# A change to a kernel

A Trainium2 kernel in Tile. Each change is traced through the code before it is run; then its result is given, and at the end why.

## The inputs

From the reference program:

~~~python
D_MODEL = 1024
BATCH = 1
SEQ = 256
DEPTH = 1
DEC_BATCH = 1
DEC_SEQ = 1024
PAST_LEN = 128
RET_HEADS = 4
RET_DK = 256
RET_DV = 256
RET_QK_W = RET_HEADS * RET_DK
RET_V_W = RET_HEADS * RET_DV
RET_CHUNK = 128
ROPE_BASE = 10000.0
POOL_WINDOWS = (2, 4, 8, 16)
POOL_GROUPS = 4
POOL_GW = 256
POOL_W = POOL_GROUPS * POOL_GW
MEM_TOKENS = 256
MEM_HEADS = 4
MEM_HD = 256
MEM_W = MEM_HEADS * MEM_HD
N_BRANCH = 3
D_FF = 2816
CONV_W = 3
EPS = 1e-6
IN_SPLITS = (RET_QK_W, 2 * RET_QK_W, 2 * RET_QK_W + RET_V_W, 2 * RET_QK_W + 2 * RET_V_W,
             2 * RET_QK_W + 2 * RET_V_W + POOL_W, 2 * RET_QK_W + 2 * RET_V_W + POOL_W + MEM_W)
IN_COLS = 2 * RET_QK_W + 2 * RET_V_W + POOL_W + MEM_W + N_BRANCH * D_MODEL
kernel_name = "hybrid_retention_pool_memory_encoder"
_drawn_inputs = setup_inputs
def setup_inputs(seed: int = 0) -> dict:
    key = jax.random.key(seed)
    ks = jax.random.split(key, 26)
    f32 = jnp.float32
    def nrm(k, shape, scale):
        return jax.random.normal(k, shape, f32) * scale
    def gain(k, shape):
        return 1.0 + 0.05 * jax.random.normal(k, shape, f32)
    decay_base = jnp.log(2.0 ** (5.0 + jnp.arange(RET_HEADS, dtype=f32)) - 1.0)
    L = DEPTH
    return {
        "x_prompt": nrm(ks[0], (BATCH, SEQ, D_MODEL), 1.0),
        "x_sample": nrm(ks[1], (DEC_BATCH, DEC_SEQ, D_MODEL), 1.0),
        "mem_prompt": nrm(ks[2], (BATCH, MEM_TOKENS, D_MODEL), 1.0),
        "mem_sample": nrm(ks[3], (DEC_BATCH, MEM_TOKENS, D_MODEL), 1.0),
        "g_mix_pre": gain(ks[4], (L, D_MODEL)),
        "g_mix_post": gain(ks[5], (L, D_MODEL)),
        "g_mem": gain(ks[6], (L, D_MODEL)),
        "w_in": nrm(ks[7], (L, D_MODEL, IN_COLS), D_MODEL ** -0.5),
        "decay_fwd": decay_base[None, :] + 0.1 * jax.random.normal(ks[8], (L, RET_HEADS), f32),
        "decay_bwd": decay_base[None, :] + 0.1 * jax.random.normal(ks[9], (L, RET_HEADS), f32),
        "ret_gn": gain(ks[10], (L, RET_V_W)),
        "w_ret_out": nrm(ks[11], (L, RET_V_W, D_MODEL), RET_V_W ** -0.5),
        "pool_w": nrm(ks[12], (L, POOL_GROUPS, POOL_GW, POOL_GW), POOL_GW ** -0.5),
        "pool_scale": gain(ks[13], (L, POOL_W)),
        "w_pool_out": nrm(ks[14], (L, POOL_W, D_MODEL), POOL_W ** -0.5),
        "w_mem_kv": nrm(ks[15], (L, D_MODEL, 2 * MEM_W), D_MODEL ** -0.5),
        "w_mem_out": nrm(ks[16], (L, MEM_W, D_MODEL), MEM_W ** -0.5),
        "w_o": nrm(ks[17], (L, D_MODEL, D_MODEL), D_MODEL ** -0.5),
        "g_ffn_pre": gain(ks[18], (L, D_MODEL)),
        "g_ffn_post": gain(ks[19], (L, D_MODEL)),
        "w_up": nrm(ks[20], (L, D_MODEL, 2 * D_FF), D_MODEL ** -0.5),
        "conv_w": nrm(ks[21], (L, CONV_W, 2 * D_FF), CONV_W ** -0.5),
        "conv_b": nrm(ks[22], (L, 2 * D_FF), 0.02),
        "w_down": nrm(ks[23], (L, D_FF, D_MODEL), D_FF ** -0.5),
    }
def setup_inputs(seed=0):
    import zlib
    import numpy as np
    out = dict(_drawn_inputs(seed))
    spreads = {}
    factors = {'g_mem': 8.0, 'conv_b': 3.553, 'ret_gn': 8.0, 'pool_scale': 8.0}
    for name, (base, spread) in spreads.items():
        noise = np.random.default_rng([zlib.crc32(name.encode()), seed]).standard_normal(out[name].shape)
        drawn = base * np.exp(spread * noise) if base else spread * noise
        out[name] = __import__('jax').numpy.asarray(drawn.astype(out[name].dtype))
    for name, factor in factors.items():
        out[name] = (out[name] * factor).astype(out[name].dtype)
    return out
~~~

## The kernel

This version passes the check below. Parts that the changes do not touch are left out, as marked.

~~~python
from contextlib import ExitStack
import concourse.bass as bass
import concourse.tile as tile
from concourse import mybir
from concourse._compat import with_exitstack
from concourse.masks import make_identity
F32 = mybir.dt.float32
F32R = mybir.dt.float32r
I32 = mybir.dt.int32
AF = mybir.ActivationFunctionType
ALU = mybir.AluOpType
AX = mybir.AxisListType
PSUM = bass.MemoryType.PSUM
DRAM = bass.MemoryType.DRAM
P = 128
D = 1024
TP = 256
TS = 1024
T = TP + TS
KC = D // P
NT = T // P
H = 4
HD = 256
MEM = 256
TM = 2 * MEM
C = 256
NCH = T // C
DFF = 2816
NF = DFF // P
# ... lines 30 to 35 stand in the diff
SLOT = 2 * T
PK = {}
_o = 0
for _n, _w in (("g_mix_pre", KC), ("g_mem", KC), ("g_ffn_pre", KC), ("ret_gn", KC), ("pool_scale", KC),
               ("conv_w", 2 * NF * 3), ("conv_b", 2 * NF), ("decay_fwd", H), ("decay_bwd", H)):
    PK[_n] = (_o, _w)
    _o += _w
PK_W = _o
# ... lines 44 to 50 left out
class Weights:
    RAW, RING = 2, 4
    def __init__(self, nc, pool, srcs):
        self.nc, self.pool, self.srcs = nc, pool, srcs
        self.raw, self.hl = {}, {}
        self.n_load = self.n_split = self.n_taken = self.n_done = 0
        self.limit = self.load_limit = len(srcs)
    def load(self):
        if self.n_load < self.load_limit and self.n_load < self.n_split + self.RAW:
            t = self.pool.tile([P, 1024], F32, tag="wr", name="wr", bufs=self.RAW)
            self.nc.sync.dma_start(out=t, in_=self.srcs[self.n_load])
            self.raw[self.n_load] = t
            self.n_load += 1
    def split(self):
        if not self.can_split():
            return
        if self.n_split >= self.n_load:
            self.load()
        h = self.pool.tile([P, 1024], F32R, tag="wh", name="wh", bufs=self.RING)
        l = self.pool.tile([P, 1024], F32R, tag="wl", name="wl", bufs=self.RING)
        self.split_to(h[:], l[:])
        self.hl[self.n_split - 1] = (h, l)
    def split_to(self, h, l):
        r = self.raw.pop(self.n_split)
        self.nc.scalar.activation(h, r[:], AF.Copy)
        self.nc.vector.tensor_tensor(out=l, in0=r[:], in1=h.bitcast(F32), op=ALU.subtract)
        self.n_split += 1
        self.load()
    def tick(self):
        self.load()
        self.split()
    def take(self, n=1):
        self.n_done = self.n_taken
        while self.n_split < self.n_taken + n:
            self.split()
        out = [self.hl.pop(self.n_taken + i) for i in range(n)]
        self.n_taken += n
        while self.n_split < self.n_taken + 2 and self.can_split():
            self.split()
        return out
    def can_split(self):
        return self.n_split < min(self.limit, self.load_limit, self.n_done + self.RING)
@with_exitstack
def encoder(ctx: ExitStack, tc: tile.TileContext, a: dict):
    nc = tc.nc
    const = ctx.enter_context(tc.tile_pool(name="const", bufs=1))
    dram = ctx.enter_context(tc.tile_pool(name="scratch", bufs=1, space=DRAM))
    tiny = ctx.enter_context(tc.tile_pool(name="tiny", bufs=1))
    wpool = ctx.enter_context(tc.tile_pool(name="w", bufs=1, side="right"))
    big = ctx.enter_context(tc.tile_pool(name="big", bufs=1))
    ctx.enter_context(tc.manual_schedule())
    slots = {"n": 0, "bx": None}
    def slot(shape, dt=F32R):
        n = slots["n"]
        slots["n"] += 1
        pool, tag, bufs = (big, "b", 8) if n % 10 < 8 else (slots["bx"], "bx", 2)
# ... lines 107 to 112 left out
        if len(shape) > 1:
            v = v.rearrange(f"p ({' '.join(names)}) -> p {' '.join(names)}",
                            **{k: s for k, s in zip(names[1:], shape[1:])})
        return v
    def hilo(src, hi, lo, scale=None):
        if scale is None:
            nc.scalar.activation(hi, src, AF.Copy)
            nc.vector.tensor_tensor(out=lo, in0=src, in1=hi.bitcast(F32), op=ALU.subtract)
        else:
            nc.scalar.activation(hi, src, AF.Copy, scale=scale)
            nc.vector.scalar_tensor_tensor(out=lo, in0=src, scalar=scale, in1=hi.bitcast(F32),
                                           op0=ALU.mult, op1=ALU.subtract)
# ... lines 125 to 128 left out
    def rsqrt(pool, v, n, mul):
# ... lines 130 to 132 left out
        nc.vector.tensor_scalar(out=x, in0=v, scalar1=mul, scalar2=EPS, op0=ALU.mult, op1=ALU.add)
        nc.vector.tensor_scalar(out=y[:].bitcast(I32), in0=x[:].bitcast(I32), scalar1=1, scalar2=None,
                                op0=ALU.logical_shift_right)
        nc.vector.tensor_scalar(out=y[:].bitcast(I32), in0=y[:].bitcast(I32), scalar1=-1.0,
                                scalar2=float(0x5F3759DF), op0=ALU.mult, op1=ALU.add)
        for _ in range(3):
            nc.vector.tensor_tensor(out=t, in0=y[:], in1=y[:], op=ALU.mult)
            nc.vector.scalar_tensor_tensor(out=t, in0=t[:], scalar=-0.5, in1=x[:], op0=ALU.mult, op1=ALU.mult)
            nc.vector.scalar_tensor_tensor(out=y, in0=t[:], scalar=1.5, in1=y[:], op0=ALU.add, op1=ALU.mult)
        return y
    def rsqrt_act(pool, v, between=None):
# ... lines 144 to 152 left out
        nc.vector.scalar_tensor_tensor(out=y, in0=t[:], scalar=1.5, in1=y[:], op0=ALU.add, op1=ALU.mult)
        return y
    w_in = a["w_in"]
    srcs = [a["w_kv"][i] for i in range(16)]
# ... lines 157 to 178 left out
    for _ in range(2):
        srcs += [a["w_down"][i] for i in range(NF)]
    ws = Weights(nc, wpool, srcs)
    wo_at = up_at - KC
    ws.limit = wo_at
# ... lines 184 to 190 left out
    def col(name, i=0, n=1):
        o, _ = PK[name]
        return pk[:, o + i:o + i + n]
# ... lines 194 to 203 left out
    om_d = [dram.tile([P, 2, T], F32, name=f"omd{h}") for h in range(H)]
# ... lines 205 to 208 left out
    h2_d = dram.tile([P, KC, T], F32, name="h2d")
    fg_d = [dram.tile([P, T], F32, name=f"fgd{i}") for i in range(NF)]
    bg = []
    def sums():
        lag = 2
        def stage(i, q):
            u, v = (a["w_up"][n].rearrange("p (a b) -> p a b", b=512) for n in (q, NF + q))
            both = lambda x: x.unsqueeze(1).to_broadcast([P, 2, 512])
            s12, s34 = s12_d[q], s34_d[q]
# ... lines 218 to 235 left out
    def tick(step=True):
# ... lines 237 to 261 left out
    def mmb(*shape):
        return bank(ps_mm, shape, "mm", "mm")
# ... lines 264 to 286 left out
    def load_x(src, n=D, eng=nc.gpsimd):
# ... lines 288 to 303 left out
    def x_stats():
# ... lines 305 to 314 left out
        xrs = rsqrt(s0, xss[:], NT, 1.0 / D)
        for c in range(4):
            rs[c] = load_x(a["xT"][:, c, :], T)
        yield
        yield
        xrb = s0.tile([P, T], F32, name="xrb")
        for o, n in GROUPS:
# ... lines 322 to 326 left out
        def scale(c):
            if c < KC:
                nc.vector.tensor_tensor(out=rs[c], in0=rs[c][:], in1=xrb[:], op=ALU.mult)
        scale(0)
        for c in range(KC):
            scale(c + 1)
            r = rs.pop(c)
            s = slot([2, T])
            hilo(r[:], s[:, 0, :], s[:, 1, :], col("g_mix_pre", c))
            hT.append(s)
            if c + 4 < KC:
                rs[c + 4] = load_x(a["xT"][:, c + 4, :], T)
# ... lines 339 to 345 left out
    def decay_tables():
        d = col("decay_fwd", 0, 2 * H)
# ... lines 348 to 351 left out
        nc.vector.tensor_scalar(out=s, in0=u[:], scalar1=2.0, scalar2=None, op0=ALU.add)
# ... lines 353 to 355 left out
        nc.vector.tensor_scalar(out=r, in0=s2[:], scalar1=2.0 / 19, scalar2=2.0 / 17, op0=ALU.mult, op1=ALU.add)
        for k in range(7, -1, -1):
            nc.vector.tensor_tensor(out=r, in0=r[:], in1=s2[:], op=ALU.mult)
            nc.vector.tensor_scalar(out=r, in0=r[:], scalar1=2.0 / (2 * k + 1), scalar2=None, op0=ALU.add)
# ... lines 360 to 363 left out
        nc.scalar.activation(cdec, lg[:], AF.Exp, scale=float(C))
        for h in range(H):
            for dr in range(2):
                sc = lg[:, dr * H + h:dr * H + h + 1]
                nc.scalar.activation(qdec[:, dr, h, :], kcol("cmi" if dr else "ip1"), AF.Exp, scale=sc)
                nc.scalar.activation(kdec[:, dr, h, :], kcol("j" if dr else "cm1j"), AF.Exp, scale=sc)
# ... lines 370 to 374 left out
        for h in range(H):
            dt = dtab[:, h].rearrange("p a b -> p (a b)")
            nc.vector.tensor_scalar(out=dt, in0=rel[:, 0, :], scalar1=lg[:, h:h + 1], scalar2=None, op0=ALU.mult)
            nc.vector.scalar_tensor_tensor(out=dt, in0=rel[:, 1, :], scalar=lg[:, H + h:H + h + 1], in1=dt,
                                           op0=ALU.mult, op1=ALU.add)
# ... lines 380 to 383 left out
    bg.append(mem_stats())
    bg.append(x_stats())
    bg.append(decay_tables())
    with tc.tile_pool(name="st0", bufs=3) as stp:
        done = []
        for m in range(8):
            (wh, wl), = ws.take()
            b = (chb if m % 2 else mmb)(TM)
            for c in range(KC):
                mm3(b, wh[:, c * P:(c + 1) * P], wl[:, c * P:(c + 1) * P], memT[c][:, 0, :], memT[c][:, 1, :],
                    c == 0, c == KC - 1)
            done.append((m, b))
# ... lines 396 to 408 left out
        for h in range(H):
            w2 = ws.take(2)
            for j in range(2):
                b = mmb(2, HD)
                for i in range(2):
                    ts = slice((2 * j + i) * P, (2 * j + i + 1) * P)
                    for c in range(KC):
                        wh, wl = (w[:, (c % 4) * HD:(c % 4 + 1) * HD] for w in w2[c // 4])
                        mm3(b[:, i, :], memT[c][:, 0, ts], memT[c][:, 1, ts], wh, wl, c == 0, c == KC - 1)
                o = stp.tile([P, TM], F32, tag="st", name="st")
                for i in range(2):
                    nc.scalar.activation(o[:, i * HD:(i + 1) * HD], b[:, i, :], AF.Copy,
                                         scale=mrs[:, 2 * j + i:2 * j + i + 1])
                nc.gpsimd.dma_start(out=vm_d[h][:, 2 * j:2 * j + 2, :],
                                    in_=o[:].rearrange("p (a b) -> p a b", b=HD))
                tick()
    drain()
    p0.close()
    def fm_groups(wh, wl, src, groups=GROUPS):
        for o, n in groups:
            b = mmb(n)
            for c in range(KC):
# ... lines 431 to 443 stand in the diff
    mq_done = set()
    def mem_chain():
        jobs = [(h, j) for h in range(H) for j in range(NCH)]
        kraw, vraw, khl, vhl, qs, pr, pt = {}, {}, {}, {}, {}, {}, {}
        def load_k(h):
            kraw[h] = mp.tile([P, 2, TM], F32, tag="kraw", name="kraw")
            nc.sync.dma_start(out=kraw[h], in_=km_d[h][:])
# ... lines 451 to 453 left out
        def split_k(h):
            t = khl[h] = mp.tile([P, 2, 2, TM], F32R, tag="khl", name="khl")
            hilo(kraw.pop(h)[:], t[:, 0], t[:, 1])
            if h + 1 < H:
                load_k(h + 1)
        def split_v(h):
            t = vhl[h] = mp.tile([P, 2, 4, HD], F32R, tag="vhl", name="vhl")
            hilo(vraw.pop(h)[:], t[:, 0], t[:, 1])
            if h + 1 < H:
                load_v(h + 1)
        def split_q(n):
            h, j = jobs[n]
            t = qs[n] = mp.tile([P, 2, 2, C], F32R, tag="qhl", name="qhl", bufs=2)
            hilo(mq[h][:, :, j * C:(j + 1) * C], t[:, 0], t[:, 1])
        def scores(n):
            h, j = jobs[n]
            q, k, mo = qs.pop(n), khl[h], (MEM if j else 0)
            b = chb(2, MEM)
            for i in range(2):
                for d in range(2):
                    ts = slice(i * P, (i + 1) * P)
# ... lines 475 to 482 left out
            for i in range(2):
                nc.scalar.activation(e[:, i, :], b[:, i, :], AF.Exp, scale=HD ** -0.5, bias=mx[:, i:i + 1],
# ... lines 485 to 489 left out
        def transp(n):
            e = pr.pop(n)
# ... lines 492 to 496 left out
            hilo(b, t[:, 0], t[:, 1])
        def pv(n):
            h, j = jobs[n]
            t, v, mo = pt.pop(n), vhl[h], (2 if j else 0)
            b = chb(2, C)
            for d in range(2):
                ds = slice(d * P, (d + 1) * P)
# ... lines 504 to 507 left out
            nc.scalar.activation(o, b, AF.Copy)
            nc.gpsimd.dma_start(out=om_d[h][:, :, j * C:(j + 1) * C], in_=o[:])
        load_k(0)
        load_v(0)
        for _ in range(4):
# ... lines 513 to 515 left out
        while 0 not in mq:
# ... lines 517 to 521 left out
        while t < n + 2:
# ... lines 523 to 529 left out
            if t < n:
                scores(t)
                if t + 1 < n:
# ... lines 533 to 535 left out
                    while h not in mq:
                        yield
                    split_q(t + 1)
                    if j == NCH - 1:
                        mq_done.add(h)
            t += 1
            yield
    bg.append(mem_chain())
    summing[0] = sums()
    for h in range(H):
        while h >= 2 and h - 2 not in mq_done:
            tick()
        t = mp.tile([P, 2, T], F32, tag="mq", name="mq", bufs=2)
        for e in range(2):
            (wh, wl), = ws.take()
            for o, n, b in fm_groups(wh, wl, hT):
                nc.vector.tensor_copy(t[:, e, o:o + n], b)
                if e == 1 and o == GROUPS[-1][0]:
                    mq[h] = t
                tick()
    for h in range(H):
        w2 = ws.take(2)
        for j in range(NCH):
            b = mmb(2, HD)
            for i in range(2):
                ts = slice((2 * j + i) * P, (2 * j + i + 1) * P)
                for c in range(KC):
                    wh, wl = (w[:, (c % 4) * HD:(c % 4 + 1) * HD] for w in w2[c // 4])
# ... lines 564 to 575 left out
    def pool_chain():
        pieces = ((PAD, 0, TP), (PAD + TP + PAD, TP, TS))
        for g, w in enumerate(WINDOWS):
# ... lines 579 to 584 left out
            for c in range(2):
# ... lines 586 to 588 left out
                cur, lo, hi = x, PAD - 8, PW - PAD + 7
                step = 1
                while step < w:
# ... lines 592 to 596 left out
                    else:
                        k = step // 2
                        lo, hi = lo + k, hi - k
# ... lines 600 to 640 left out
        (wh, wl), = ws.take()
# ... lines 642 to 655 left out
        for (o, n, b1), (_, _, b2) in zip(fm_groups(*w2[0], hT), fm_groups(*w2[1], hT)):
# ... lines 657 to 675 left out
    def state_chain(sp):
# ... lines 677 to 679 left out
        def load(n):
            if n < len(jobs):
                h, c = jobs[n]
                kr[n] = sp.tile([P, 2, C], F32, tag="k1", name="k1", bufs=2)
                vr[n] = sp.tile([P, 2, HD], F32, tag="v1", name="v1", bufs=2)
                nc.sync.dma_start(out=kr[n], in_=k_d[h][:, c])
                nc.sync.dma_start(out=vr[n], in_=v_d[h][:, c])
# ... lines 687 to 701 left out
        def product(n):
            h, c = jobs[n]
            k, (drs, v) = kt.pop(n), vt.pop(n)
            lo, hi = drs[0], drs[-1] + 1
            bs = [chb(hi - lo, HD) for _ in range(2)]
            for d in range(2):
                ds = slice(d * P, (d + 1) * P)
                for i in range(2):
                    mm3(bs[d], k[:, 0, i, ds], k[:, 1, i, ds], v[:, 0, i, lo:hi, :], v[:, 1, i, lo:hi, :],
                        i == 0, i == 1)
            for dr in drs:
                cd = cdec[:, dr * H + h:dr * H + h + 1]
                s = sp.tile([P, 2, HD], F32, tag=f"sb{c}" if dr else "sf", name="s", bufs=1 if dr else 2)
                for d in range(2):
                    b = bs[d][:, dr - lo, :]
                    if dr or c == 1:
                        nc.scalar.activation(s[:, d, :], b, AF.Copy)
                    else:
                        nc.vector.scalar_tensor_tensor(out=s[:, d, :], in0=sf[h][:, d, :], scalar=cd, in1=b,
                                                       op0=ALU.mult, op1=ALU.add)
                if dr == 0:
                    sf[h] = s
                    nc.gpsimd.dma_start(out=st_d[h][:, c - 1], in_=s[:])
                else:
                    sb[c] = s
                    if c == NCH - 1:
                        nc.gpsimd.dma_start(out=st_d[h][:, 5], in_=s[:])
                        for c2 in (NCH - 2, NCH - 3):
                            nc.vector.scalar_tensor_tensor(out=sb[c2], in0=sb[c2 + 1][:], scalar=cd, in1=sb[c2][:],
                                                           op0=ALU.mult, op1=ALU.add)
                            nc.gpsimd.dma_start(out=st_d[h][:, 3 + c2 - 2], in_=sb[c2][:])
        load(0)
        load(1)
        for _ in range(4):
# ... lines 736 to 743 left out
    with tc.tile_pool(name="rgp", bufs=1) as rp:
# ... lines 745 to 756 left out
    def ret_chain(rp):
# ... lines 758 to 761 left out
        def load(n):
            if n >= len(jobs):
                return
            h, c = jobs[n]
            r = raw[n] = {}
            for nm, src in (("q", q_d[h][:, c]), ("k", k_d[h][:, c]), ("v", v_d[h][:, c])):
                r[nm] = rp.tile([P, 2, C], F32, tag=f"{nm}r", name="qkvr")
                nc.sync.dma_start(out=r[nm], in_=src)
            r["g"] = rp.tile([P, 2, C], F32, tag="gr", name="gr", bufs=3)
            nc.sync.dma_start(out=r["g"], in_=g_d[h][:, :, c * C:(c + 1) * C])
# ... lines 772 to 779 left out
        def split(n):
# ... lines 781 to 783 left out
            for nm in ("k", "q", "v"):
                q[nm] = rp.tile([P, 2, 2, C], F32R, tag=f"{nm}hl", name="qkvhl", bufs=1 if nm == "k" else 2)
                hilo(raw[n][nm][:], q[nm][:, 0], q[nm][:, 1])
        def scores(n):
# ... lines 788 to 790 left out
            for j in range(2):
                js = slice(j * P, (j + 1) * P)
# ... lines 793 to 797 left out
            hilo(s[:], t[:, 0], t[:, 1])
            if sides(c):
                u = sts[n] = rp.tile([P, 2, 2, 2, HD], F32R, tag="shl", name="shl")
                for dr in sides(c):
                    hilo(raw[n][dr][:], u[:, 0, :, dr, :], u[:, 1, :, dr, :])
        def output(n):
            h, c = jobs[n]
            q, v, t = qkv[n]["q"], qkv[n]["v"], st.pop(n)
            bi = chb(2, HD)
            for i in range(2):
                ts = slice(i * P, (i + 1) * P)
# ... lines 809 to 811 left out
            src = bi
            drs = sides(c)
            if drs:
                s = sts.pop(n)
                lo, hi = drs[0], drs[-1] + 1
                nc.scalar.activation(y, bi, AF.Copy)
                src = y
                for i in range(2):
                    ts = slice(i * P, (i + 1) * P)
                    b = chb(hi - lo, HD)
                    for d in range(2):
                        mm3(b, q[:, 0, d, ts], q[:, 1, d, ts], s[:, 0, d, lo:hi, :], s[:, 1, d, lo:hi, :],
                            d == 0, d == 1)
                    for dr in drs:
                        nc.vector.scalar_tensor_tensor(out=y[:, i, :], in0=b[:, dr - lo, :],
                                                       scalar=qdec[:, dr, h, i:i + 1], in1=y[:, i, :],
                                                       op0=ALU.mult, op1=ALU.add)
            bs = tiny.tile([P, 2, 6], F32, tag="bs", name="bs")
            ag = tiny.tile([P, 2, 2], F32, tag="ag", name="ag")
            for i in range(2):
                nc.vector.bn_stats(out=bs[:, i, :], in_=src[:, i, :])
                nc.vector.bn_aggr(out=ag[:, i, :], in_=bs[:, i, :])
            rs = rsqrt(tiny, ag[:, :, 1], 2, 1.0)
            for i in range(2):
                nc.vector.tensor_scalar(out=y[:, i, :], in0=src[:, i, :], scalar1=ag[:, i, 0:1],
                                        scalar2=rs[:, i:i + 1], op0=ALU.subtract, op1=ALU.mult)
        def transp(n):
            h, c = jobs[n]
            y = yn.pop(n)
# ... lines 841 to 845 left out
            nc.vector.tensor_tensor(out=o, in0=b, in1=raw.pop(n)["g"][:], op=ALU.mult)
            nc.gpsimd.dma_start(out=yr_d[h][:, :, c * C:(c + 1) * C], in_=o[:])
        load(0)
# ... lines 849 to 852 left out
        load(1)
        yield
        for n in range(len(jobs)):
# ... lines 856 to 862 left out
            load(n + 2)
# ... lines 864 to 866 left out
    def gate_unit(m, pool, step):
        (wh, wl), = ws.take()
        for o, n, b in fm_groups(wh, wl, hT):
            gate_out(m, pool, o, n, b)
            tick(step and (n == 512 or m == 0))
# ... lines 872 to 875 left out
    rs_ = ExitStack()
    rp = rs_.enter_context(tc.tile_pool(name="rtp", bufs=1))
    bg.append(ret_chain(rp))
    m = 0
    while bg:
        gate_unit(m, rp, True)
        m += 1
    rs_.close()
    ds.close()
    rights = ExitStack()
    slots["bx"] = rights.enter_context(tc.tile_pool(name="bx", bufs=1, side="right"))
    lp = rights.enter_context(tc.tile_pool(name="lhs", bufs=1, side="right"))
# ... lines 888 to 894 stand in the diff
        if n == 512:
            return op.tile([P, 512], F32, tag="h2s", name="h2s", bufs=2)
        return op.tile([P, 256], F32, tag="gate256", name="gate256")
    def load_branch(src, cs):
        out = []
        for c in cs:
            s = slot([2, T])
            for o in (0, T // 2):
                r = xtile()
                nc.sync.dma_start(out=r[:, 0:T // 2], in_=src[c // 2][:, c % 2, o:o + T // 2])
                hilo(r[:, 0:T // 2], s[:, 0, o:o + T // 2], s[:, 1, o:o + T // 2])
            out.append(s)
        return out
    def load_wo(n):
        out = []
        while ws.n_split < wo_at:
            ws.split()
        for _ in range(n):
            s = slot([2, D])
            if ws.n_split >= ws.n_load:
                ws.load()
            ws.split_to(s[:, 0, :], s[:, 1, :])
            out.append(s)
        return out
    def gain(src):
        t = op.tile([P, D], F32, tag="gpost", name="gpost")
        nc.sync.dma_start(out=t, in_=src.to_broadcast([P, D]))
        return t
    branches = ((2, om_d), (1, yp_d), (0, yr_d))
    for _ in summing[0]:
        pass
# ... lines 926 to 932 stand in the diff
    (wh, wl), = ws.take()
# ... lines 934 to 940 stand in the diff
        ws.tick()
    zs.close()
    ps_f = ctx.enter_context(tc.tile_pool(name="ps_f", bufs=2, space=PSUM))
    turn = [0]
    def role(r):
        return ps_f.tile([P, 512], F32, tag=r, name="f", bufs=2)
    def fbank():
        turn[0] += 1
        return role("abde"[turn[0] % 4])
    def mmb(n):
# ... lines 951 to 960 stand in the diff
        return gt
    for bi, (br, _) in enumerate(branches):
        bT = nxt
# ... lines 964 to 971 stand in the diff
                    else:
                        wo += load_wo(KC - 4)
                        late = list(zip(groups, gts))
                        groups = ()
                for (o, n, b), gt in zip(groups, gts):
# ... lines 977 to 986 stand in the diff
                if br:
                    nxt = load_branch(branches[bi + 1][1], range(2))
                else:
# ... lines 990 to 995 stand in the diff
    def finish(t, bs, x, bank):
        u = xtile()
        v = xtile()
        ss = tiny.tile([P, 3], F32, tag="ss", name="ss", bufs=2)
        for i in range(2):
            nc.vector.tensor_tensor(out=u[:, i * 512:(i + 1) * 512], in0=bs[i], in1=gpost[:, i * 512:(i + 1) * 512],
                                    op=ALU.mult)
            nc.scalar.activation(bs[i], bs[i], AF.Square, scale=D ** -0.5, accum_out=ss[:, i:i + 1])
        yield
        nc.vector.scalar_tensor_tensor(out=ss[:, 0:1], in0=ss[:, 0:1], scalar=EPS, in1=ss[:, 1:2],
                                       op0=ALU.add, op1=ALU.add)
        rs = rsqrt_act(tiny, ss[:, 0:1])
        yield
        nc.vector.scalar_tensor_tensor(out=x, in0=u[:], scalar=rs[:, 0:1], in1=x[:], op0=ALU.mult, op1=ALU.add)
        nc.gpsimd.dma_start(out=x2_d[t][:], in_=x[:])
        yield
        nc.scalar.activation(v, x[:], AF.Square, scale=D ** -0.5, accum_out=ss[:, 2:3])
        yield
        nc.vector.tensor_scalar(out=ss[:, 2:3], in0=ss[:, 2:3], scalar1=EPS, scalar2=None, op0=ALU.add)
        r2 = rsqrt_act(tiny, ss[:, 2:3])
        yield
        nc.vector.tensor_scalar(out=v, in0=x[:], scalar1=r2[:, 0:1], scalar2=None, op0=ALU.mult)
        yield
        yield
        for hf in range(2):
            b = bank().rearrange("p (a b) -> p a b", b=P)
# ... lines 1022 to 1027 stand in the diff
            nc.gpsimd.dma_start(out=h2_d[:, 4 * hf:4 * hf + 4, t * P:(t + 1) * P], in_=s[:])
            yield
    LA = 3
    tiles = list(range(TP // P, NT)) + list(range(TP // P))
    order = [(t, c) for t in tiles for c in range(KC)]
    lh = {}
    def acc_split(n):
# ... lines 1035 to 1041 stand in the diff
                next(g)
            except StopIteration:
                bg.remove(g)
    def late_merge(i):
        (o, n, b), gt = late[i]
        merge(0, KC - 1, o, n, b, gt)
    hmap = {}
    for nm, cs in (("B11", range(4)), ("B21", range(4)), ("T2", range(4)), ("T1", range(4)), ("T3", range(4)),
                   ("B22", range(4)), ("T4", range(4))):
# ... lines 1051 to 1053 left out
    def hterm(nm, c, w):
        i = hmap[nm, c, w]
        if i >= 40:
            return hslots[8][:, i - 40, :]
        return hslots[i // 5][:, (i % 5) * HS:(i % 5 + 1) * HS]
    def put(nm, c, src):
        hilo(src, hterm(nm, c, 0), hterm(nm, c, 1))
    early = {}
    def early_load(k):
        r = wpool.tile([P, 1024], F32, tag="wr", name="wr", bufs=Weights.RAW)
        early[k] = r[:].rearrange("p (a b) -> p a b", b=HS)
# ... lines 1065 to 1078 stand in the diff
        if sign > 0:
            nc.vector.tensor_tensor(out=o, in0=x, in1=y, op=ALU.subtract)
        else:
            nc.vector.scalar_tensor_tensor(out=o, in0=x, scalar=-1.0, in1=y, op0=ALU.mult, op1=ALU.subtract)
    late_merge(0)
    for n in range(LA):
        acc_split(n)
    for n, (t, c) in enumerate(order):
        i_t = n // KC
        if c == 0:
            bs = [fbank()[:] for _ in range(2)]
        acc_split(n + LA)
        l = lh.pop(n)
        for i in range(2):
            cs = slice(i * 512, (i + 1) * 512)
            mm3(bs[i], l[:, 0, :], l[:, 1, :], wo[c][:, 0, cs], wo[c][:, 1, cs], c == 0, c == KC - 1)
        step()
        if c == KC - 2:
            x = xtile()
            nc.sync.dma_start(out=x, in_=a["x"][t])
        if i_t == 0:
            if c in (0, 1):
                late_merge(c + 1)
            elif c in (2, 3):
                wo += load_wo(1)
            elif c == 4:
                ws.limit = len(srcs)
                ws.n_taken = ws.n_done = ws.n_split
# ... lines 1107 to 1158 stand in the diff
        nc.vector.scalar_tensor_tensor(out=z[:, 1:n], in0=src[:, 0:n - 1], scalar=col("conv_w", i),
                                       in1=z[:, 1:n], op0=ALU.mult, op1=ALU.add)
        yield
        nc.vector.scalar_tensor_tensor(out=z[:, 0:n - 1], in0=src[:, 1:n], scalar=col("conv_w", i + 2),
                                       in1=z[:, 0:n - 1], op0=ALU.mult, op1=ALU.add)
    def centre(z, src, u, m):
        nc.scalar.activation(z, src, AF.Identity, scale=col("conv_w", 3 * (u * NF + m) + 1),
                             bias=col("conv_b", u * NF + m))
    where = {nm: up_at + i for i, nm in enumerate(stream)}
    def unit(nm, q, k):
        h, l = ws.hl[where[nm, q]]
        cs = slice(k * 512, (k + 1) * 512)
        return h[:, cs], l[:, cs]
    def release(nm, q):
        ws.hl.pop(where[nm, q])
        ws.n_taken += 1
        ws.n_done += 1
    def product(b, w, nm, first, last, cs=range(4)):
        for c in cs:
            ks = slice(c * P, (c + 1) * P)
            for k, (x, y) in enumerate(((0, 0), (0, 1), (1, 0))):
                nc.tensor.matmul(b, w[x][:, ks], hterm(nm, c, y), start=first and c == k == 0,
                                 stop=last and c == 3 and k == 2, skip_group_check=True)
    def prompt(b, w, half):
        for c in range(4):
            ks = slice(c * P, (c + 1) * P)
            k = 4 * half + c
            mm3(b, w[0][:, ks], w[1][:, ks], h2p[:, k, 0, :], h2p[:, k, 1, :], k == 0, k == KC - 1)
    def snap(o, b):
        nc.scalar.activation(o, b, AF.Copy)
        return o
    def add(o, x, y):
        nc.vector.tensor_tensor(out=o, in0=x, in1=y, op=ALU.add)
    def minus(o, x, y):
        nc.vector.scalar_tensor_tensor(out=o, in0=x, scalar=-1.0, in1=y, op0=ALU.mult, op1=ALU.subtract)
    def half_tile():
# ... lines 1195 to 1205 stand in the diff
            d["e1"] = role("e")[:, 0:TP]
        prompt(d["e1"], unit("u0", q, half), half)
    def pr1_out(q):
        d = Q[q]
        z = d["pg"] = up.tile([P, TP], F32, tag="pg", name="pg", bufs=2)
        e = d.pop("e1")
        centre(z, e, 0, q)
        for _ in taps(z, e, TP, 3 * q):
            pass
        nc.scalar.activation(z, z[:], AF.Gelu_apprx_tanh)
    def c11(q):
        d = Q[q]
        d["ug"] = ugtile()
        add(d["ug"][:, LO], d.pop("b"), d.pop("s1"))
    def p2(q):
        d = Q[q]
        d["b"] = role("b")[:]
        product(d["b"], unit("u0", q, 1), "B21", True, True)
        c11(q)
        release("u0", q)
        ws.split()
    def pr2(q, half):
        d = Q[q]
        if half == 0:
            d["e2"] = role("e")[:, 0:TP]
        prompt(d["e2"], unit("a2", q, half), half)
    def pr2_out(q):
        d = Q[q]
        z = up.tile([P, TP], F32, tag="pv", name="pv", bufs=2)
        e = d.pop("e2")
        centre(z, e, 1, q)
        for _ in taps(z, e, TP, 3 * (NF + q)):
            pass
        g = d.pop("pg")
        nc.vector.tensor_tensor(out=g, in0=g[:], in1=z[:], op=ALU.mult)
        nc.gpsimd.dma_start(out=fg_d[q][:, 0:TP], in_=g[:])
    def conv_u(q):
        d = Q[q]
        d["zg"] = xtile()
        centre(d["zg"], d["ug"][:], 0, q)
        yield from taps(d["zg"], d["ug"], TS, 3 * q)
        nc.scalar.activation(d["zg"], d["zg"][:], AF.Gelu_apprx_tanh)
    def conv_v(q):
        d = Q[q]
        zv = op.tile([P, TS], F32, tag="gpost", name="zv")
        centre(zv, d["uv"][:], 1, q)
        yield
        yield from taps(zv, d["uv"], TS, 3 * (NF + q))
# ... lines 1254 to 1256 left out
        nc.gpsimd.dma_start(out=fg_d[q][:, TP:T], in_=zg[:])
        d.clear()
    def p4(q):
        d = Q[q]
        product(d["d"], unit("a2", q, 1), "T4", False, True)
        minus(d["uv"][:, LO], d["d"], d["u2"])
    gsl, first_g = {}, []
    halves = (0, 640)
    def g_load(hb, k):
        n = min(4, NF - 4 * k)
        t = big.tile([P, SLOT], F32, tag="b", name="b", bufs=8)
        for i in range(n):
# ... lines 1269 to 1313 stand in the diff
    add(u4, x5, d0["u2"])
    ws.split()
    pr1(1, 0)
    pr1(1, 1)
    d0["uv"] = xtile()
    minus(d0["uv"][:, HI], d0["d"], u4)
    c11(0)
    release("u0", 1)
    ws.split()
    release("s12", 0)
    ws.split()
    product(x5, unit("s34", 0, 1), "B22", False, True)
    add(d0["ug"][:, HI], x5, d0["u2"])
    release("s34", 0)
    ws.split()
    pr1_out(0)
    pr2(0, 0)
    pr2(0, 1)
    cu = conv_u(0)
    next(cu)
    p4(0)
    release("a2", 0)
    ws.split()
    for _ in cu:
        pass
    cv = conv_v(0)
    next(cv)
    pr2_out(0)
    c11(1)
    pr1_out(1)
    next(cv)
    for q in range(1, NF):
        d, more = Q[q], q + 1 < NF
        product(d["a"], unit("s12", q, 1), "T2", False, True)
        d["u2"] = snap(half_tile(), d["a"])
        next(cv)
        pr2(q, 0)
        next(cv, None)
        d["d"] = role("d")[:]
        product(d["d"], unit("s34", q, 0), "T3", True, True)
        if not more:
            for k in range(2):
                g = pair[:, k * 1280:(k + 1) * 1280].rearrange("p (a b) -> p a b", b=640)
                hilo(gsl[0, k], g[:, 0, :], g[:, 1, :])
                first_g.append(g)
        product(d["a"], unit("s12", q, 0), "T1", False, True)
        u4 = snap(half_tile(), d["a"])
        release("s12", q)
        ws.split()
        pr2(q, 1)
        d["uv"] = xtile()
        minus(d["uv"][:, HI], d["d"], u4)
        pr2_out(q)
        if more:
            p1(q + 1)
        if q + 2 == NF:
            g_load(0, 0)
        product(d["a"], unit("s34", q, 1), "B22", False, True)
        snap(d["ug"][:, HI], d["a"])
        release("s34", q)
# ... lines 1374 to 1376 left out
        if more:
            pr1(q + 1, 0)
# ... lines 1379 to 1384 left out
        if more:
            pr1(q + 1, 1)
# ... lines 1387 to 1392 left out
    for _ in cv:
        pass
    ups.close()
    hcs.close()
    fp = ctx.enter_context(tc.tile_pool(name="ffn", bufs=1, reuse_waits="tile"))
    gpost2 = []
    def last_half(i, hf, b, res, ss):
        j = op.tile([P, 512], F32, tag="h2s", name="junk", bufs=2)
        nc.scalar.activation(j, b, AF.Square, scale=D ** -0.5, accum_out=ss[:, hf, i:i + 1])
    def last_gain(i, hf, b, res):
        cs = slice(hf * 512, (hf + 1) * 512)
        nc.vector.tensor_tensor(out=res[i][:, cs], in0=b, in1=gpost2[0][:, cs], op=ALU.mult)
    def close_tile(t, res, rs, x):
        for h in range(2):
            cs = slice(h * 512, (h + 1) * 512)
            nc.vector.scalar_tensor_tensor(out=res[:, cs], in0=res[:, cs], scalar=rs, in1=x[:, cs],
                                           op0=ALU.mult, op1=ALU.add)
            (nc.sync if h == 0 else nc.scalar if t == NT - 1 else nc.gpsimd).dma_start(out=a["out"][t][:, cs], in_=res[:, cs])
    def load_x2(t):
        x = xtile()
        nc.sync.dma_start(out=x, in_=x2_d[t][:])
        return x
    def close_first(res, ss):
        yield
        nc.vector.tensor_tensor(out=ss[:, 0, :], in0=ss[:, 0, :], in1=ss[:, 1, :], op=ALU.add)
# ... lines 1418 to 1420 left out
        for i in range(5):
            if i < 4:
                xs[i + 1] = load_x2(i + 1)
            close_tile(i, res[i], rs[:, i:i + 1], xs.pop(i))
# ... lines 1425 to 1427 left out
    for hb in range(2):
        gls = {}
        last = 2 * NF - (8 if hb else 0)
        def g_split(n):
# ... lines 1432 to 1440 left out
            hilo(gsl[hb, n % NF], g[:, 0, :], g[:, 1, :])
            gls[n] = g
        if hb == 0:
            gls.update(enumerate(first_g))
# ... lines 1445 to 1447 left out
        if hb == 0:
            gpost2.append(gain(a["g_ffn_post"]))
        ss = fp.tile([P, P], F32, tag="fss", name="fss", bufs=2)[:, 0:10].rearrange("p (a b) -> p a b", b=5)
        res = [fp.tile([P, D], F32, tag=f"res{i}", name="res") for i in range(5)]
        bs = [fbank()[:] for _ in range(5)]
        held = []
        def partial(i, n, w):
            k, gl = n % NF, gls[n]
            ts = slice(i * P, (i + 1) * P)
            cs = slice((k % 2) * 512, (k % 2 + 1) * 512)
            mm3(bs[i], gl[:, 0, ts], gl[:, 1, ts], w[0][:, cs], w[1][:, cs], k == 0, k == NF - 1)
        for n in range(2 * NF):
            if n == NF:
                for i in range(5):
                    last_half(i, 0, bs[i], res, ss)
                    last_gain(i, 0, bs[i], res)
                bs = [fbank()[:] for _ in range(5)]
# ... lines 1465 to 1508 left out
def _prepare(i, np):
# ... lines 1510 to 1521 left out
    up = _unit_fm(i["w_up"][0], np)
# ... lines 1523 to 1573 left out
~~~

## The check

Each version is built for the chip and then run in the instruction-level simulator with its race detector on. The run must end, and the outputs must be finite and agree with the reference within bounds. A version can fail by a data race, a semaphore race, a deadlock, NaN or inf, wrong values, a read of memory that it has not written, or a refusal by the build. The simulator fills memory that was never written with NaN and refuses most reads of bytes that still belong to an earlier tile. Tile gives a tile its slot at its first write; tiles of one tag take their slots in the order in which the code first writes them, while other ready work may be reordered; a deadlock over slots is found when the kernel is built.

## Change 1, to the kernel above

~~~diff
--- before.py
+++ after.py
@@ -30,6 +30,7 @@
 EPS = 1e-6
 WINDOWS = (2, 4, 8, 16)
 GROUPS = ((0, 512), (512, 512), (1024, 256))
+MERGED = ((TP, 512), (TP + 512, 512), (0, TP))
 PAD = 16
 PW = PAD + TP + PAD + TS + PAD
 PCOLS = PW - 2 * PAD
@@ -431,13 +432,13 @@
                 cs = slice(c * P, (c + 1) * P)
                 mm3(b, wh[:, cs], wl[:, cs], src[c][:, 0, o:o + n], src[c][:, 1, o:o + n], c == 0, c == KC - 1)
             yield o, n, b
-    def fm_kouter(wh, wl, src):
-        bs = [mmb(n) for _, n in GROUPS]
+    def fm_kouter(wh, wl, src, groups=GROUPS):
+        bs = [mmb(n) for _, n in groups]
         for c in range(KC):
             cs = slice(c * P, (c + 1) * P)
-            for (o, n), b in zip(GROUPS, bs):
+            for (o, n), b in zip(groups, bs):
                 mm3(b, wh[:, cs], wl[:, cs], src[c][:, 0, o:o + n], src[c][:, 1, o:o + n], c == 0, c == KC - 1)
-        return [(o, n, b) for (o, n), b in zip(GROUPS, bs)]
+        return [(o, n, b) for (o, n), b in zip(groups, bs)]
     pa = ExitStack()
     mp = pa.enter_context(tc.tile_pool(name="memp", bufs=1))
     mq = {}
@@ -888,7 +889,10 @@
     op = ctx.enter_context(tc.tile_pool(name="outp", bufs=1))
     accs = ExitStack()
     accp = accs.enter_context(tc.tile_pool(name="acc", bufs=1))
-    acc = [accp.tile([P, T], F32, name=f"acc{i}") for i in range(KC)]
+    acc_s = [accp.tile([P, TS], F32, name=f"acc{i}") for i in range(KC)]
+    acc_p = rights.enter_context(tc.tile_pool(name="accp", bufs=1, side="right")).tile([P, KC, TP], F32, name="accp")
+    def acc(c, o, n):
+        return acc_p[:, c, o:o + n] if o < TP else acc_s[c][:, o - TP:o - TP + n]
     def xtile():
         return op.tile([P, D], F32, tag="x", name="x", bufs=3)
     def stile(n):
@@ -926,7 +930,8 @@
     summing[0] = None
     nxt = load_branch(om_d, range(2))
     for c in range(2, KC):
-        nc.sync.dma_start(out=acc[c], in_=om_d[c // 2][:, c % 2, :])
+        for o, n in ((0, TP), (TP, TS)):
+            nc.sync.dma_start(out=acc(c, o, n), in_=om_d[c // 2][:, c % 2, o:o + n])
     while m < 23:
         gate_unit(m, None, False)
         m += 1
@@ -934,7 +939,8 @@
     groups = fm_kouter(wh, wl, hT)
     for c in range(2, KC):
         s = slot([2, T])
-        hilo(acc[c][:], s[:, 0, :], s[:, 1, :])
+        for o, n in ((0, TP), (TP, TS)):
+            hilo(acc(c, o, n), s[:, 0, o:o + n], s[:, 1, o:o + n])
         nxt.append(s)
     for o, n, b in groups:
         gate_out(23, None, o, n, b)
@@ -951,10 +957,10 @@
         return fbank()[:, 0:n]
     def merge(br, m, o, n, b, gt):
         if br == 2:
-            nc.vector.tensor_tensor(out=acc[m][:, o:o + n], in0=b, in1=gt[:, 0:n], op=ALU.mult)
+            nc.vector.tensor_tensor(out=acc(m, o, n), in0=b, in1=gt[:, 0:n], op=ALU.mult)
         else:
             nc.vector.tensor_tensor(out=gt[:, 0:n], in0=b, in1=gt[:, 0:n], op=ALU.mult)
-            nc.vector.tensor_tensor(out=acc[m][:, o:o + n], in0=acc[m][:, o:o + n], in1=gt[:, 0:n], op=ALU.add)
+            nc.vector.tensor_tensor(out=acc(m, o, n), in0=acc(m, o, n), in1=gt[:, 0:n], op=ALU.add)
     def load_gate(br, m, o, n):
         gt = stile(n)
         nc.sync.dma_start(out=gt[:, 0:n], in_=gate_d[br * 8 + m][:, o:o + n])
@@ -964,8 +970,8 @@
         for m in range(KC):
             (wh, wl), = ws.take()
             if m in (0, KC - 1):
-                gts = [load_gate(br, m, o, n) for o, n in GROUPS]
-                groups = fm_kouter(wh, wl, bT)
+                gts = [load_gate(br, m, o, n) for o, n in MERGED]
+                groups = fm_kouter(wh, wl, bT, MERGED)
                 if m:
                     if br:
                         nxt += load_branch(branches[bi + 1][1], range(2, KC))
@@ -977,10 +983,10 @@
                     merge(br, m, o, n, b, gt)
                     ws.tick()
             else:
-                gts = [load_gate(br, m, *GROUPS[0]), None, load_gate(br, m, *GROUPS[2])]
-                for i, (o, n, b) in enumerate(fm_groups(wh, wl, bT)):
+                gts = [load_gate(br, m, *MERGED[0]), None, load_gate(br, m, *MERGED[2])]
+                for i, (o, n, b) in enumerate(fm_groups(wh, wl, bT, MERGED)):
                     if i == 0:
-                        gts[1] = load_gate(br, m, *GROUPS[1])
+                        gts[1] = load_gate(br, m, *MERGED[1])
                     merge(br, m, o, n, b, gts[i])
                     ws.tick()
             if m == KC - 3:
@@ -990,6 +996,7 @@
                     wo = load_wo(2)
                     gpost = gain(a["g_mix_post"])
     HS = TS // 2
+    raws = []
     def big_tile(dt=F32R):
         return big.tile([P, SLOT], dt, tag="b", name="b", bufs=8)
     hslots = [big_tile() for _ in range(2)]
@@ -1022,6 +1029,13 @@
             for i in range(4):
                 c = 4 * hf + i
                 nc.tensor.transpose(b[:, i, :], v[:, c * P:(c + 1) * P], ident[:])
+            if t >= NT - 2:
+                o = t * P - TP
+                for i in range(4):
+                    c = 4 * hf + i
+                    nc.scalar.activation(raws[0][:, c, o:o + P], b[:, i, :], AF.Copy, scale=col("g_ffn_pre", c))
+                yield
+                continue
             s = op.tile([P, 4, P], F32, tag="h2s", name="h2s", bufs=2)
             for i in range(4):
                 nc.scalar.activation(s[:, i, :], b[:, i, :], AF.Copy, scale=col("g_ffn_pre", 4 * hf + i))
@@ -1035,7 +1049,7 @@
         if n < len(order):
             t, c = order[n]
             l = lh[n] = lp.tile([P, 2, P], F32R, tag="lh", name="lh", bufs=LA + 1)
-            hilo(acc[c][:, t * P:(t + 1) * P], l[:, 0, :], l[:, 1, :])
+            hilo(acc(c, t * P, P), l[:, 0, :], l[:, 1, :])
     def step():
         for g in list(bg):
             try:
@@ -1065,14 +1079,11 @@
         nc.sync.dma_start(out=early[k], in_=h2_d[:, 2 * k:2 * k + 2, TP:TP + HS])
     ups = ExitStack()
     up = None
-    h2r = {}
-    def h2_load(k, alloc):
-        r = h2r[k] = alloc()
-        if k < KC:
-            nc.sync.dma_start(out=r, in_=h2_d[:, k, TP:T])
-        else:
-            o = 4 * (k - KC)
-            nc.sync.dma_start(out=r[:].rearrange("p (a b) -> p a b", b=TP), in_=h2_d[:, o:o + 4, 0:TP])
+    trs = ExitStack()
+    def h2_prompt_load(k):
+        r = xtile()
+        nc.sync.dma_start(out=r[:].rearrange("p (a b) -> p a b", b=TP), in_=h2_d[:, 4 * k:4 * k + 4, 0:TP])
+        return r
     def ugtile():
         return up.tile([P, TS], F32, tag="ug", name="ug", bufs=2)
     def mix(o, x, y, sign=1.0):
@@ -1107,52 +1118,44 @@
                 ws.load_limit = ws.n_split + 4
         if i_t in (1, 2, 3, 4) and c == 2:
             ws.tick()
-        if (i_t, c) in ((5, 4), (5, 5), (7, 0), (7, 1)):
+        if (i_t, c) in ((5, 4), (5, 5)):
             early_load(len(early))
         if i_t == 6 and c % 2 == 0:
             put("B11", c // 2, early[c // 4][:, (c // 2) % 2, :])
+        k1, k2 = slice(0, 4), slice(4, 8)
+        if i_t == NT - 2 and c in (3, 5) or i_t == NT - 1 and c in (1, 2):
+            o = 0 if i_t == NT - 2 else 256
+            r1, r2, r4 = (raws[0][:, k, x + o:x + o + 256] for k, x in ((k1, 0), (k1, HS), (k2, HS)))
+            if c in (3, 1):
+                mix(r1, r1, r2)
+            else:
+                mix(r2, r4, r2)
         if i_t == NT - 1:
-            if 1 <= c <= 4:
-                put("B21", c - 1, early[2 + (c - 1) // 2][:, (c - 1) % 2, :])
             if c in (0, 1, 2, 3, 6, 7):
                 hslots.append(big_tile())
-            if c == 6:
-                mix(h2r[0][:, 0:HS], h2r[0][:, 0:HS], h2r[0][:, HS:])
-            if c == 7:
-                put("T1", 0, h2r[0][:, 0:HS])
+            if c in (3, 4):
+                for k in (0, 1) if c == 3 else (2, 3):
+                    put("B21", k, raws[0][:, 4 + k, 0:HS])
+            if c >= 5:
+                for k in ((0,), (1, 2), (3,))[c - 5]:
+                    put("T1", k, raws[0][:, k, 0:HS])
+            if c == 4:
+                ws.load_limit = len(srcs)
+                ws.load()
         if c == KC - 1:
             bg.append(finish(t, bs, x, (lambda: role("e")[:]) if i_t >= NT - 2 else (lambda: fbank()[:])))
-        if (i_t, c) == (NT - 1, KC - LA - 1):
+        if (i_t, c) == (NT - 3, KC - LA - 1):
             accs.close()
-            up = ups.enter_context(tc.tile_pool(name="up", bufs=1, reuse_waits="tile"))
-            h2p = up.tile([P, KC, 2, TP], F32R, name="h2p")
-            h2_load(0, ugtile)
-            h2_load(4, ugtile)
-            ws.load_limit = len(srcs)
-            ws.load()
+            raws.append(trs.enter_context(tc.tile_pool(name="raws", bufs=1, reuse_waits="tile")).tile(
+                [P, KC, TS], F32, name="raws"))
+            for k in range(KC):
+                nc.sync.dma_start(out=raws[0][:, k, 0:768], in_=h2_d[:, k, TP:TP + 768])
     rights.close()
     hcs = ExitStack()
     hc = hcs.enter_context(tc.tile_pool(name="hc", bufs=1, side="right", reuse_waits="tile"))
     hslots.append(hc.tile([P, 16, HS], F32R, name="hc"))
-    def terms(c):
-        lo, hi = slice(0, HS), slice(HS, TS)
-        r1, r2 = h2r.pop(c), h2r.pop(c + 4)
-        if c:
-            mix(r1[:, lo], r1[:, lo], r1[:, hi])
-            put("T1", c, r1[:, lo])
-            yield
-        mix(r1[:, hi], r2[:, hi], r1[:, hi])
-        put("B22", c, r2[:, hi])
-        yield
-        mix(r2[:, hi], r1[:, lo], r2[:, hi], -1.0)
-        put("T3", c, r1[:, hi])
-        yield
-        put("T2", c, r2[:, hi])
-        mix(r2[:, lo], r2[:, hi], r2[:, lo], -1.0)
-        yield
-        put("T4", c, r2[:, lo])
-    def prompt_terms(k):
-        r = h2r.pop(KC + k)[:].rearrange("p (a b) -> p a b", b=TP)
+    def prompt_terms(k, r):
+        r = r[:].rearrange("p (a b) -> p a b", b=TP)
         cs = slice(4 * k, 4 * k + 4)
         hilo(r, h2p[:, cs, 0, :], h2p[:, cs, 1, :])
     def taps(z, src, n, i):
@@ -1195,11 +1198,11 @@
         return op.tile([P, HS], F32, tag="h2s", name="u2", bufs=2)[:]
     Q = [{} for _ in range(NF)]
     LO, HI = slice(0, HS), slice(HS, TS)
-    def p1(q):
+    def p1(q, s1=None):
         d = Q[q]
         d["a"] = role("a")[:]
         product(d["a"], unit("u0", q, 0), "B11", True, True)
-        d["s1"] = snap(up.tile([P, HS], F32, tag="s1", name="s1", bufs=2)[:], d["a"])
+        d["s1"] = snap(up.tile([P, HS], F32, tag="s1", name="s1", bufs=2)[:] if s1 is None else s1, d["a"])
     def pr1(q, half):
         d = Q[q]
         if half == 0:
@@ -1269,45 +1272,50 @@
             v = t[:, i * 640:(i + 1) * 640]
             nc.sync.dma_start(out=v, in_=fg_d[4 * k + i][:, halves[hb]:halves[hb] + 640])
             gsl[hb, 4 * k + i] = v
-    def gptile():
-        return op.tile([P, TS], F32, tag="gpost", name="hr")
     step()
-    h2_load(1, gptile)
-    p1(0)
-    p1(1)
-    for _ in terms(0):
-        step()
-    step()
-    h2_load(5, xtile)
-    h2_load(2, xtile)
+    R = raws[0]
+    s1s = op.tile([P, TS], F32, tag="gpost", name="s1s")
+    p1(0, s1s[:, LO])
+    p1(1, s1s[:, HI])
     d0, d1 = Q[0], Q[1]
     d0["b"], d1["b"] = role("b")[:], role("b")[:]
     d0["d"], x5 = role("d")[:], role("d")[:]
-    for c in range(4):
-        one = range(c, c + 1)
-        product(d0["b"], unit("u0", 0, 1), "B21", c == 0, c == 3, one)
-        product(d1["b"], unit("u0", 1, 1), "B21", c == 0, c == 3, one)
-        product(d0["a"], unit("s12", 0, 1), "T2", False, c == 3, one)
-        product(x5, unit("s12", 0, 0), "T1", c == 0, c == 3, one)
-        product(d0["d"], unit("s34", 0, 0), "T3", c == 0, c == 3, one)
-        if c == 3:
-            break
-        while bg:
+    put("T3", 0, R[:, 0, HI])
+    put("T3", 1, R[:, 1, HI])
+    step()
+    put("T3", 2, R[:, 2, HI])
+    put("T3", 3, R[:, 3, HI])
+    step()
+    put("B22", 0, R[:, 4, HI])
+    put("B22", 1, R[:, 5, HI])
+    step()
+    put("B22", 2, R[:, 6, HI])
+    put("B22", 3, R[:, 7, HI])
+    step()
+    for k in range(4):
+        mix(R[:, 4 + k, HI], R[:, k, LO], R[:, 4 + k, HI], -1.0)
+        put("T2", k, R[:, 4 + k, HI])
+        if k == 1:
             step()
-        if c == 0:
-            h2_load(6, xtile)
-        for _ in terms(c + 1):
-            pass
-        if c == 0:
-            h2_load(KC, ugtile)
-            h2_load(KC + 1, ugtile)
-            h2_load(3, gptile)
-            h2_load(7, xtile)
-        elif c == 1:
-            for k in range(2):
-                prompt_terms(k)
-            pr1(0, 0)
-            pr1(0, 1)
+    step()
+    product(d0["b"], unit("u0", 0, 1), "B21", True, True)
+    product(d1["b"], unit("u0", 1, 1), "B21", True, True)
+    product(x5, unit("s12", 0, 0), "T1", True, True)
+    product(d0["d"], unit("s34", 0, 0), "T3", True, True)
+    while bg:
+        step()
+    product(d0["a"], unit("s12", 0, 1), "T2", False, True)
+    hr = [h2_prompt_load(k) for k in range(2)]
+    mix(R[:, 4:8, LO], R[:, 4:8, HI], R[:, 4:8, LO], -1.0)
+    for k in range(4):
+        put("T4", k, R[:, 4 + k, LO])
+    trs.close()
+    up = ups.enter_context(tc.tile_pool(name="up", bufs=1, reuse_waits="tile"))
+    h2p = up.tile([P, KC, 2, TP], F32R, name="h2p")
+    for k in range(2):
+        prompt_terms(k, hr[k])
+    pr1(0, 0)
+    pr1(0, 1)
     release("u0", 0)
     d0["u2"] = snap(half_tile(), d0["a"])
     u4 = half_tile()
~~~

### Trace

1. Hunks in order.
 - `MERGED` is (256,512), (768,512), (0,256).
 - `fm_kouter` takes groups.
 - `acc` becomes eight left tiles of 4 KiB plus `acc_p` of 8 KiB on the right, read through `acc(c, o, n)`.
 - The om_d loads and their hilo run in two pieces.
 - `merge` and `acc_split` use the new helper; gate loads use `MERGED`.
 - `raws` [P, 8, 1024] is added. `finish` writes tiles 8 and 9 into it and skips DRAM for them.
 - `h2_load` and `terms` are removed; `h2_prompt_load` is added.
 - Early loads drop to two, and in-place mixes run at i_t 8 and 9.
 - B21 and T1 puts read `raws`. The accs close moves to i_t 7, and `up` opens much later.
 - `p1` takes `s1`.
 - The opening of the up phase is rewritten with `s1s` in tag "gpost".

2. Merge coverage. MERGED covers 256..767, 768..1279 and 0..255, and none crosses TP=256, so each `acc(...)` call stays in one tile. Gate tiles still number two "h2s" and one "gate256". For late merges, `late[0]` covers tiles 2..5 and runs before the loop. The split for t=2, c=7 is made at n=4, after it. `late[1]` (tiles 6..9) and `late[2]` (tiles 0, 1) run at c=0 and c=1 of i_t 0, long before their tiles. No gap.

3. Closing accs. At i_t=7, c=4, n=60 and `acc_split(63)` is the last sample split (t=9, c=7). From n=64 the tiles are 0 and 1, which read `acc_p`, and that lives until `rights.close()`. The left pool is then replaced by `raws`: 8*1024*4 = 32 KiB, equal to 8*4 KiB. Nothing still reads the old tiles.

4. Space. Before, acc 40 + bx 20 + lhs 4 = 64 KiB. Now 32 + 20 + 4 + 8 = 64 KiB. Later `raws` 32 + `hc` 16*512*4 = 32 gives 64 KiB. `up` opens after `trs.close()` and replaces `raws`; its tags are not enlarged. The sum does not grow.

5. Do the `raws` loads see finished data? They read h2_d tokens 256..1023, tiles 2..7. Tile 7 is i_t 5, its `finish` appended at c=7. The generator has seven yields before the halves, so half 0 runs on the eighth step (i_t 6, c=7) and half 1 on the ninth (i_t 7, c=0). Both are traced before c=4 of i_t 7, and the DRAM tile carries the dependency. Tile 8 reaches half 0 at i_t 7, c=7, when `raws[0]` exists. Tile 9 writes at i_t 8, c=7 and i_t 9, c=0. Offsets 768 and 896 fill the rest.

6. Mixes. At i_t 8, c=3 forms r1-r2 and c=5 forms r4-r2 on columns 0..255 and 512..767, all from the DMA. At i_t 9, c=1 and c=2 do the other halves after tile 9's last write at c=0. r1 uses r2 before r2 changes. B21 reads rows 4..7 LO while unmixed; T1 reads rows 0..3 LO mixed. Later T3, B22 (raw HI), T2 = -T1 - r2hi and T4 = -T2 - r2lo equal the removed `terms`.

7. Slots of "b". The skip of c=4, 5 in appends matches the old code. The numbering lines are left out; taking five terms per slot in the listed order, B21 needs slots 1..3 at c=3, 4 (six exist), T1 k=0 needs slots 4 and 5 at c=5, and k=3 needs slot 6 at c=7 with slot 6 appended at c=6. First writes keep append order.

8. PSUM. `product(x5, ..., True, True)` starts only at c=k=0 and covers four c, as the split calls did. T2 adds onto `d0["a"]` without a start. By the Trainium skill's PSUM page, a matmul without `first_mm` adds where the bit is set, and the ScalarE `snap` read leaves the bits alone. B11 set them, so the sum is right.

9. Prompt path. Tiles 0 and 1 still go to h2_d; `while bg` drains both finishes before `h2_prompt_load` reads. Two "x" tiles out of three are taken, then read by `prompt_terms`. `h2p` is assigned before `prompt` reads it. `p1` with `s1` never evaluates `up.tile`.

10. `s1s`: its tag "gpost" sits in `op`, `bufs=1`, and the tile call gives no bufs, so one slot. Its predecessor `gpost` has its last read in stage 1 of the last `finish`, run by the `step()` just before. Taking the slot is fine. `p1(0, s1s[:, LO])` and `p1(1, s1s[:, HI])` write it.

11. Who frees `s1s`? `c11(0)` pops the LO half before conv_u(0). The HI half is read by `c11(1)`. The printed order is `cv = conv_v(0)`, `next(cv)`, `pr2_out(0)`, `c11(1)`. Does `next(cv)` need the slot? `conv_v` runs `zv = op.tile([P, TS], F32, tag="gpost", name="zv")` and `centre(zv, d["uv"][:], 1, q)` before its first yield. So zv's first write comes while `s1s` still has a later reader. Formerly s1 lived in `up` tag "s1" with two buffers, and the gptile loads were consumed before this point.

12. Can the reader go first? `centre` for zv is on ScalarE. Behind it is `pr2_out(0)`'s own `centre` on ScalarE, whose result the Vector taps need, and `c11(1)`'s add follows those taps on VectorE. The Trainium skill's PSUM page gives ScalarE and VectorE queues as strict FIFO. In printed order: zv waits for `c11(1)`; `c11(1)` sits behind the taps; the taps wait for the z centre; that sits behind zv. A closed cycle. By data alone the add is ready (`d1["b"]` done, second "ug" buffer free), so a reordering builder could escape. The kernel enters `tc.manual_schedule()`, which points to code order being kept; its exact freedom is not shown.

13. Remaining: `ws.load()` at i_t 9, c=4 takes a "wr" slot freed by early[0..1] at i_t 6, c=6. The load limit then rises as before. No second fault.

14. Weighing: arithmetic, coverage and space close by steps 2 to 9. The one fault is the single "gpost" slot wanted by zv before `s1s`'s HI half is read. It would be met when slots are assigned at build, as a deadlock, certain if code order is kept. The forecast is a deadlock, with the doubt resting on reordering.

Verdict before the run: it deadlocks (chance of passing: 14 in 100).

### Result

The version deadlocked.

~~~text
DeadlockException: Deadlock detected!
Tile f_16533 (needed by I-16534, InstMatmult from kernel.py::127) is waiting for a slot of tag 'e' of pool 'ps_f' (bufs=2); all of that tag's slots are held by f_16388, f_16453.
Tile wr_16633 (needed by I-16634, InstDMACopy from kernel.py::62) is waiting for a slot of tag 'wr' (without tag= or offset=, a tile's tag is its name) of pool 'w' (bufs=2); all of that tag's slots are held by wr_16498, wr_16579.
Tile zv_16502 (needed by I-16503, InstActivation from kernel.py::1168) is waiting for a slot of tag 'gpost' of pool 'outp' (bufs=1); all of that tag's slots are held by s1s_16166.
If the tiles on a line above must be live at the same time, raise bufs= for their tag or give some of them another tag.
  line 1577, in kernel: with tile.TileContext(nc) as tc:
~~~

## Trying a fix

Steps 11 and 12 found it: `zv_16502` waits for the one "gpost" slot of `outp`, held by `s1s_16166`, whose HI half `c11(1)` reads only later. The "e" and "wr" lines likely follow from blocked ScalarE work. The reader must precede zv's first write.

~~~diff
--- before.py
+++ after.py
@@ -1345,8 +1345,8 @@
     for _ in cu:
         pass
+    c11(1)
     cv = conv_v(0)
     next(cv)
     pr2_out(0)
-    c11(1)
     pr1_out(1)
     next(cv)
~~~

With `c11(1)` first, the last read of `s1s` precedes `zv`, so the single "gpost" slot can pass on. The add needs `d1["b"]`, already complete, and the second of two "ug" buffers; no tile or byte is added. The bank of tag "b" is freed earlier. The remaining risk is another deadlock or a wrong value hidden behind this one, in the rewritten opening or the left-out lines, so a pass is likely but not sure. Chance of passing: 82 in 100.

The patched version passed the check.

The run confirms that reading `s1s` before `zv` is written closes the slot deadlock, and the check met no second fault behind it; the patched version was not run on a chip. It cures the fault and gives up no tile and no part of the change, only the freedom to issue `zv`'s `centre` ahead of that add. By the printed lines, the call could also stand before `p4(0)`. That the "e" and "wr" waits followed from blocked ScalarE work fits the pass, but no run isolates it.

## Why change 1 failed

The deciding rule is Tile's slot rule, given by the check's text: a tile takes its slot at its first write. With one buffer, every reader of the earlier tile must be able to finish before that write. That code order is kept rests on `tc.manual_schedule()` and the result.

Before the change, `s1` had its own tag in `up` with two buffers, and the gptile loads that used "gpost" were read before `conv_v(0)`.

On a chip. The build stops while the instructions are being ordered, so no program exists and nothing reaches a chip.

The trace in hindsight. Steps 11 and 12 decided it. Recounts agree for n=60 and n=63, 64 KiB on both sides, seven yields, and the slots for B21 and T1.

Step 13 is false in "The load limit then rises": the code runs `ws.load_limit = len(srcs)` first and `ws.load()` after it. Nothing follows from that. Step 9 is loose in saying that `while bg` drains both finishes: tile 0's generator ends on the second separate `step()` of the opening, so only tile 1's is left for the loop. Both still end before `h2_prompt_load`.

Step 12 left open whether the builder could move the ready add ahead; the result shows that it did not. Step 7 assumed the order inside `hmap`, whose lines are left out. The trace named no second fault, and the patched version passed without one showing.

To carry over. When a temporary moves into a tag with one buffer, find its last reader, for each half of the tile, and check that it can finish before the first write of the tag's next tile. By its data and by code order alone, a reader that comes earlier in the code does not wait for that write. Where it comes later, follow the engine queues between the two: under a manual schedule it may be held behind that write even if its data is ready.
